# A change to a kernel

A Trainium2 kernel in raw Bass. Each change is traced through the code before it is run; then its result is given, and at the end why.

## The inputs

From the reference program:

~~~python
D_MODEL = 1024
BATCH = 1
SEQ = 512
DEPTH = 1
HEAD_DIM = 128
HEADS_PER_GROUP = 4
ATTN_GROUPS = ((128, 1), (512, 4), (2048, 16))
N_ATTN_GROUPS = len(ATTN_GROUPS)
ATTN_HEADS = HEADS_PER_GROUP * N_ATTN_GROUPS
ATTN_QK_WIDTH = ATTN_HEADS * HEAD_DIM
ATTN_OUT_WIDTH = HEADS_PER_GROUP * HEAD_DIM
BLOCK = 128
ROPE_THETA = 500000.0
ROPE_DIM = HEAD_DIM // 4
SSM_WIDTH = 512
SSM_GROUP = 16
SSM_GROUPS = SSM_WIDTH // SSM_GROUP
SSM_STATE = 64
DT_MIN = 0.001
DT_MAX = 0.1
D_FF = -(-8 * D_MODEL // (3 * 256)) * 256
PLE_DIM = 256
EPS = 1e-6
IN_WIDTH = 3 * ATTN_QK_WIDTH + SSM_WIDTH + 2 * D_MODEL
D_RNN = 1280
RNN_BLOCK = 64
N_RNN_BLOCKS = D_RNN // RNN_BLOCK
CONV_WIDTH = 4
LRU_C = 8.0
N_HEADS_MLA = 16
QK_NOPE = 64
QK_ROPE = 32
V_HEAD = 64
Q_LORA = 384
KV_LORA = 256
ROPE_THETA_2 = 10000.0
Q_BLOCK = 128
D_FF_2 = 2816
FFN_CONV = 3
D_IN = D_RNN + Q_LORA + KV_LORA + QK_ROPE + 2 * D_MODEL
_drawn_inputs = setup_inputs
def setup_inputs(seed=0):
    out = dict(first_inputs(seed))
    for name, value in second_inputs(seed + 1).items():
        if name != "x":
            out[name + "_2"] = value
    return out
def setup_inputs(seed=0):
    import zlib
    import numpy as np
    out = dict(_drawn_inputs(seed))
    spreads = {}
    factors = {'g_mix': 4.196,
     'a_re': 64.0,
     'a_im': 3.316,
     'log_dt': 3.399,
     'b_re': 4.681,
     'b_im': 4.644,
     'c_re': 4.599,
     'c_im': 4.662,
     'b_ada_2': 3.9,
     'norm1_g_2': 8.0,
     'conv_b_2': 7.179,
     'b_gate_a_2': 64.0,
     'b_gate_x_2': 59.294,
     'q_norm_g_2': 8.0,
     'w_uq_2': 2.888,
     'kv_norm_g_2': 8.0,
     'norm2_g_2': 8.0,
     'ffn_conv_b_2': 34.467,
     'final_g_2': 7.57}
    for name, (base, spread) in spreads.items():
        noise = np.random.default_rng([zlib.crc32(name.encode()), seed]).standard_normal(out[name].shape)
        drawn = base * np.exp(spread * noise) if base else spread * noise
        out[name] = __import__('jax').numpy.asarray(drawn.astype(out[name].dtype))
    for name, factor in factors.items():
        out[name] = (out[name] * factor).astype(out[name].dtype)
    return out
~~~

## The kernel

This version passes the check below. Parts that the changes do not touch are left out, as marked.

~~~python
import math
from contextlib import ExitStack
import numpy as np
import concourse.bass as bass
from concourse import mybir
F32 = mybir.dt.float32
F32R = mybir.dt.float32r
BF16 = mybir.dt.bfloat16
I32 = mybir.dt.int32
ALU = mybir.AluOpType
ACT = mybir.ActivationFunctionType
AX = mybir.AxisListType.X
ADD, SUB, MUL, MAX, MIN = ALU.add, ALU.subtract, ALU.mult, ALU.max, ALU.min
T = 512
CB = 8
W = CB * 128
NRAW, NHL = 4, 3
NTILE = 80
NCHUNK = 286
# ... lines 20 to 25 left out
SMALL = [("g_mix", 8), ("g_ffn", 8), ("g_final", 8), ("n1", 8), ("n2", 8), ("gf2", 8), ("b_ada", 48),
         ("convw", 40), ("convb", 10), ("ba", 10), ("bx", 10), ("lru", 10), ("qg", 3), ("kg", 2),
         ("fcw", 132), ("fcb", 44), ("dskip", 4), ("are", 16), ("aim", 16), ("ldt", 16),
# ... lines 29 to 32 left out
    SOFF[_n] = _o
    _o += _w
NSMALL = _o
HALF, S_N1, S_N2, S_GF = 94, 32, 40, 48
ST_M, ST_D, ST_1, ST_2, ST_R1, ST_R12, ST_V2, ST_K, ST_Q, ST_N3, ST_F, ST_SP, ST_MM, ST_MD = (
# ... lines 38 to 54 stand in the diff
class Counts:
    def __init__(self, nc, ctx):
        self.nc, self.ctx = nc, ctx
        self.sems, self.total, self.value, self.known = {}, {}, {}, None
    def sem(self, kind):
# ... lines 60 to 63 left out
    def sig(self, kind, *key, by=1):
        name = SHARED.get(kind, kind)
        n = self.total.get(name, 0) + by
        self.total[name] = n
        if (kind,) + key in self.value:
            raise ValueError(f"{kind} {key} twice")
        self.value[(kind,) + key] = n
        return self.sem(kind), by
    def at(self, kind, *key):
        if self.known is None:
            return self.sem(kind), 1
        return self.sem(kind), self.known[(kind,) + key]
# ... lines 76 to 83 left out
X_RAW = range(51, 59)
XG, RBS = [(22, 23), (24, 25), (26, 27), (28, 29), (67, 68), (69, 70), (71, 72), (73, 74)], 66
N1 = [(2 * k, 2 * k + 1) for k in range(8)]
U = range(16, 20)
# ... lines 88 to 93 left out
QT, KT, VT, VN, PT_, PR = (51, 54), (52, 55), (53, 56), (57, 58), (61, 62), (59, 60)
# ... lines 95 to 113 left out
QL, KL = [(49, 50), (30, 31), (72, 73)], [(32, 33), (47, 48)]
# ... lines 115 to 132 left out
def program(nc, blocks, wst, xT, pT, small, consts, pos1, pos2, cT, wadaT, bcmp, ccmp, gblk, spare, spare2, us, ys, out):
    ctx = ExitStack()
    with ctx:
        def sb(name, shape, dt=F32):
            return ctx.enter_context(nc.sbuf_tensor(name, shape, dt))
        raw = sb("raw", [128, NRAW * W])
        whi = sb("whi", [128, NHL * W], F32R)
        wlo = sb("wlo", [128, NHL * W], F32R)
        sm = sb("sm", [128, NSMALL])
        ident = sb("ident", [128, 128])
# ... lines 143 to 145 left out
        mod = sb("mod", [128, 48])
# ... lines 147 to 156 left out
        B = [ctx.enter_context(nc.psum_tensor(f"bank{i}", [128, 512], F32))[:, :] for i in range(8)]
        counts = Counts(nc, ctx)
        sig, at = counts.sig, counts.at
        def now(kind):
            return counts.sem(kind), counts.total[kind]
        def F(i, n=1):
            return tf[i] if n == 1 else wide[i]
        def R(i):
            return tr[i]
        def col(name, i=0, n=1):
            return sm[:, SOFF[name] + i:SOFF[name] + i + n]
        def half(ap, c):
            return ap[:, 256 * c:256 * c + 256].rearrange("p (i c) -> p i c", i=16)
        first, done = {}, {}
        def made(name, m):
            return at("blk", done[name, m])
        def chunk_at(name, m):
            return first.get((name, m), 0) // CB
        def on_pool(c):
            return first.get(("uq", 0), 10 ** 6) // CB <= c <= first.get(("pm", 2), 0) // CB
        def lo_at(c):
            return at("log" if on_pool(c) else "lov", c)
        m_prev, m_diag, m_blk = 0, 128, 256
        def prob(h, n):
            o = 1280 * (h % 2) + (1152, 896, 512, 0)[n]
            return wide[PM][:, o:o + (n + 1) * 128]
        def tensor(e):
            count = [0]
            def blk(name, k, m, bank, hi, lo, start, stop):
# ... lines 186 to 192 stand in the diff
                done[name, m] = n
                o = c % NHL * W + n % CB * 128
                e.matmul(bank, whi[:, o:o + 128], hi, start=start, stop=False)
                e.matmul(bank, whi[:, o:o + 128], lo, start=False, stop=False)
                e.matmul(bank, wlo[:, o:o + 128], hi, start=False, stop=stop).then_inc(*sig("blk", n))
            def proj(name, m, bank, ops, ks=None, k0=0, need=None):
                for k in range(len(ops)) if ks is None else ks:
                    if need:
                        e.wait_ge(*at("oplo", need, k))
                    hi, lo = ops[k]
                    blk(name, k0 + k, m, bank, R(hi), R(lo), k == 0, k == len(ops) - 1)
            def proj2(a, ma, ba, b, mb, bb, ops, need, k0=0):
                for k in range(len(ops)):
                    proj(a, ma, ba, ops, [k], k0, need)
                    proj(b, mb, bb, ops, [k], k0)
# ... lines 208 to 218 left out
            def total3(name, tmp, bank):
                e.wait_ge(*at("sq", name, 7))
                for j in range(4):
                    ins = e.matmul(bank[:, j:j + 1], F(tmp)[:, j * 128:(j + 1) * 128], ones[:, 0:1], start=False, stop=True,
                                   skip_group_check=True)
                ins.then_inc(*sig("tot", name))
            def busy(bank, n):
                for _ in range(n):
                    e.matmul(bank[:, 128:256], ones[:, :], ones[:, :], start=True, stop=True)
            def spread(name, dg, bank):
                e.wait_ge(*at("dg", name))
                e.matmul(bank, ones[:, :], F(dg), start=True, stop=True).then_inc(*sig("rb", name))
            def turn(bank, tile, n, kind, *key):
                for c in range(n):
# ... lines 233 to 247 stand in the diff
                if a < 12:
                    return at(("q_sb", "k_sb", "v_sb")[part], a)
                return at("gate", s - 36)
            def score(b, part):
                h, g = b // 3, b % 3
                q, k = F(QT[b % 2]), F(KT[b % 2])
                bank = B[2 + part]
                if part == 0:
                    e.wait_ge(*at("ropek", b))
                    if b == 0:
                        e.wait_ge(*at("masks"))
                    else:
                        e.wait_ge(*at("o_sb", b - 1))
                elif b >= 3:
                    e.wait_ge(*at("pt1", b - 3))
                if g == 0:
                    parts = [[(0, 0, 128, m_diag), (1, 128, 256, m_prev)], [(2, 0, 256, m_prev), (3, 256, 256, m_prev)]][part]
                else:
                    parts = [(n, n * 128, 128, m_diag if g == 1 else m_blk) for n in range(4)]
                for n, o, w, mo in parts:
                    k0 = (n - 1) * 128 if w == 256 else n * 128
                    e.matmul(bank[:, o:o + w], q[:, n * 128:(n + 1) * 128], k[:, k0:k0 + w], start=True, stop=False)
                    ins = e.matmul(bank[:, o:o + w], identb[:, :], maskb[:, mo:mo + w], start=False, stop=True)
                ins.then_inc(*sig("sc", b, part))
            def values(b):
                g = b % 3
                e.wait_ge(*at("pt1" if g == 0 else "pt0", b))
                vn, p0, p1 = F(VN[b % 2]), F(PT_[0]), F(PT_[1])
                for n in range(4):
                    if g:
                        src, keys = p0[:, n * 128:(n + 1) * 128], [n]
                    elif n < 2:
                        src, keys = p0[:, n * 128:(2 * n + 1) * 128], [0] if n == 0 else [0, 1]
                    else:
                        src, keys = p1[:, (n - 2) * 256:(n - 1) * 256], [n - 1, n]
# ... lines 283 to 286 left out
            def ssm_turn(j):
                e.wait_ge(*at("bl", j))
                if j:
                    e.wait_ge(*at("ssm_t", j - 1))
                for c in range(2):
                    turn(B[5 + c], BL[c], 4, "bTp", j, c)
            def ssm_direct(j):
                e.wait_ge(*at("cp", j))
                e.wait_ge(*at("brep", j, 1))
                if j:
                    e.wait_ge(*at("y4", j - 1))
# ... lines 298 to 303 left out
            def ssm_b(j):
                e.wait_ge(*at("bT", j, 1))
# ... lines 306 to 311 left out
            def ssm_c(j):
                e.wait_ge(*at("T", j, 3))
                e.wait_ge(*at("state", j))
# ... lines 315 to 320 left out
            def rows(kind, g):
                bank = B[2 + g]
                if kind:
                    e.wait_ge(*at("rows_sb", 0, g))
# ... lines 325 to 331 left out
            def share(h):
                if h == 0:
                    e.wait_ge(*at("wts"))
                    e.wait_ge(*at("sel_r"))
# ... lines 336 to 339 left out
            for a in range(17):
                b = a - 1
                att = 0 <= b < 12
# ... lines 343 to 345 left out
                for part in range(3):
                    s = 3 * a + part
                    m = part * 12 + a % 3 * 4 + a // 3 if a < 12 else 40 + s - 36
                    if a == 0 and part < 2:
                        if part == 0:
                            proj2("in", 0, B[0], "in", 12, B[1], N1, "n1")
# ... lines 352 to 358 stand in the diff
                    if att and part == 2 and b % 3 == 0:
                        e.wait_ge(*at("p", b, 1))
# ... lines 361 to 372 stand in the diff
                    if part == 1 and phase == 1:
                        ssm_direct(j)
                    if part == 1 and att:
                        e.wait_ge(*at("vn", b))
                        e.wait_ge(*at("p", b, 0))
                        turn(B[4], PR[0], 3 if b % 3 == 0 else 4, "ptr0", b)
                    if part == 2:
                        if att:
# ... lines 381 to 385 left out
                    if a == 13 and part < 2:
# ... lines 387 to 414 left out
            for hf in range(2):
# ... lines 416 to 422 left out
                for k in range(11):
                    if k == 0:
                        ba, bb = bank("h_fd", hf, 0), bank("h_fd", hf, 1)
                    e.wait_ge(*at("oplo", "fa", 11 * hf + k))
# ... lines 427 to 471 left out
            for hf in range(2):
                bs = [bank("uv_a" if j % 2 else "uv_v", hf, j) for j in range(4)]
                for k in range(2):
# ... lines 475 to 484 left out
                    hi, lo = KL[k]
# ... lines 486 to 659 left out
            for hf in range(2):
# ... lines 661 to 669 left out
                for k in range(11):
                    e.wait_ge(*at("oplo", "ua", 11 * hf + k))
# ... lines 672 to 681 left out
        def scalar(e):
            ready = [0]
            def prep(b):
                for c in range(ready[0], min(b // CB + 3, NCHUNK)):
                    e.wait_ge(*at("w%d" % (c % NRAW), c))
                    if c >= NHL:
                        e.wait_ge(*at("blk", CB * (c - NHL + 1) - 1))
                    e.activation(whi[:, c % NHL * W:(c % NHL + 1) * W], raw[:, c % NRAW * W:(c % NRAW + 1) * W],
                                 ACT.Copy).then_inc(*sig("hi", c))
                    ready[0] = c + 1
            def start_of(name, m):
                prep(first.get((name, m), 0))
            def square(name, k, src, acc, tmp, scale=1.0):
                if k > 2:
                    e.wait_ge(*at("acc", name, k - 2))
# ... lines 697 to 726 stand in the diff
            e.activation(F(RC1), F(44), ACT.Sin).then_inc(*sig("cos", 1))
            def exps(b, part):
                g = b % 3
                h = b // 3
                if g:
                    parts = [(n, n * 128, 128) for n in range(4)]
                else:
                    parts = [[(0, 0, 128), (1, 128, 256)], [(2, 0, 256), (3, 256, 256)]][part]
                e.wait_ge(*at("neg", b, part))
                for n, o, w in parts:
                    c = ST_D + g * 16 + n * 4 + h
                    ins = e.activation(F(PR[part])[:, o:o + w], B[2 + part][:, o:o + w], ACT.Exp, scale=SCALE,
                                       bias=scl[:, 4 * (b % 2) + n:4 * (b % 2) + n + 1], accum_out=stat[:, c:c + 1])
                ins.then_inc(*sig("p", b, part))
            def gate(j):
                e.wait_ge(*made("in", 40 + j))
                e.activation(F(GATE[j]), B[j % 2], ACT.Copy if j < 7 else ACT.Sigmoid).then_inc(*sig("gate", j))
            def rows(kind, g):
                e.wait_ge(*at("rows", kind, g))
                d = DIL[g]
                src = B[2 + g][0:4, :]
                src = src if d == 1 else src.rearrange("p (r l) -> p l r", r=d)
                e.activation(nat(F(ROWS[kind][g])[0:4, :], d), src, ACT.Copy).then_inc(*sig("rows_sb", kind, g))
# ... lines 750 to 752 left out
            def ssm_b(j):
                for c in range(2):
                    e.wait_ge(*at("bTp", j, c))
                    e.activation(F(BT[c]), B[5 + c], ACT.Copy).then_inc(*sig("bT", j, c))
            def ssm_again(j):
                e.wait_ge(*at("bl", j))
                for c in range(2):
                    src = F(BL[c]).rearrange("p (k r c) -> p k r c", k=4, r=4)[:, :, 0:1, :].to_broadcast([128, 4, 4, 32])
                    e.activation(F(BREP[c]).rearrange("p (k r c) -> p k r c", k=4, r=4), src, ACT.Copy).then_inc(
                        *sig("brep", j, c))
            def ssm_direct(j):
                e.wait_ge(*at("direct", j))
                t, b7 = (x.rearrange("p (k c) -> p k c", k=4) for x in (F(TT), B[7]))
                for r in range(4):
                    rs, o = slice(32 * r, 32 * r + 32), 32 * (3 - r)
                    e.activation(t[rs, :, o:128], b7[rs, :, 0:128 - o], ACT.Copy).then_inc(*sig("T", j, r))
            def ssm_y(j):
                e.wait_ge(*at("c", j))
                e.activation(F(Y4), B[7], ACT.Copy).then_inc(*sig("y4", j))
            for a in range(17):
                b = a - 1
                att = 0 <= b < 12
# ... lines 775 to 782 left out
                if 2 <= a <= 13:
                    d = DIL[(a - 2) % 3]
                    e.wait_ge(*at("pv", a - 2))
                    src = B[2] if d == 1 else B[2].rearrange("p (r l) -> p l r", r=d)
                    e.activation(nat(F(O[(a - 2) % 3][(a - 2) // 3]), d), src, ACT.Copy).then_inc(*sig("o_sb", a - 2))
                if 1 <= a <= 12:
                    d = DIL[b % 3]
                    e.wait_ge(*made("in", 24 + b % 3 * 4 + b // 3))
                    e.activation(perm(F(VT[b % 2]), d), nat(B[(3 * b + 2) % 2], d), ACT.Copy).then_inc(*sig("v_sb", b))
# ... lines 792 to 795 left out
                if a == 14:
                    for g in range(3):
                        e.wait_ge(*at("rel", g))
# ... lines 799 to 801 left out
                if a < 12:
                    d = DIL[a % 3]
                    start_of("in", 12 + m0)
                    e.wait_ge(*made("in", m0))
                    if a:
                        e.wait_ge(*at("ropek", a - 1))
                    e.activation(F(RN)[0:32, :], B[3 * a % 2][0:32, :], ACT.Copy).then_inc(*sig("qn", a))
                    e.activation(perm(F(QT[a % 2]), d), nat(B[3 * a % 2], d), ACT.Copy).then_inc(*sig("q_sb", a))
# ... lines 810 to 1114 left out
            for m in range(8):
                if m >= 2:
                    start_of("pm", m)
                e.wait_ge(*at("gmla", m))
# ... lines 1119 to 1132 left out
            for k in range(8):
                e.wait_ge(*at("w", "n3", k))
                e.activation(R(N1[k][0]), F(CU[k % 3]), ACT.Identity, bias=mod[:, 24 + k:25 + k]).then_inc(*sig("ophi", "n3", k))
            prep(first.get(("up", 0), 0) + 8)
            p = 0
            for hf in range(2):
                for m in range(11 * hf, 11 * hf + 11):
# ... lines 1140 to 1144 left out
                    e.wait_ge(*made("up", m))
                    if m >= 3:
                        e.wait_ge(*at("oplo", "ua", m - 3))
                    e.activation(F(CG[m % 3]), B[p % 4], ACT.Identity, bias=col("fcb", m), scale=col("fcw", 88 + m)).then_inc(
# ... lines 1149 to 1153 left out
                    e.wait_ge(*made("up", 22 + m))
                    e.activation(F(CU[m % 3]), B[(p + 1) % 4], ACT.Identity, bias=col("fcb", 22 + m),
                                 scale=col("fcw", 110 + m)).then_inc(*sig("cv1", m))
# ... lines 1157 to 1169 left out
        def vector(e):
            ready = [0]
            def prep(b):
                for c in range(ready[0], min(b // CB + 3, NCHUNK)):
                    ready[0] = c + 1
                    if not on_pool(c):
                        h = c % NHL * W
                        e.wait_ge(*at("hi", c))
                        e.tensor_tensor(wlo[:, h:h + W], raw[:, c % NRAW * W:(c % NRAW + 1) * W], whi[:, h:h + W].bitcast(F32),
                                        SUB).then_inc(*sig("lov", c))
            def start_of(name, m):
                prep(first.get((name, m), 0))
            def then(ins):
                ins.then_inc(*sig("dve", counts.total.get("dve", 0)))
                e.wait_ge(*now("dve"))
            def add_up(name, k, acc, tmp):
# ... lines 1186 to 1188 left out
                e.tensor_tensor(F(acc), F(acc), F(tmp[k % 2]), ADD).then_inc(*sig("acc", name, k))
            def variance(name, bank, width, so):
                e.wait_ge(*at("tot", name))
                e.tensor_scalar(stat[:, so:so + 4], bank[:, 0:4], 1.0 / width, 1e-6, MUL, ADD).then_inc(*sig("var", name))
            def diagonal(name, so, tile):
                e.wait_ge(*at("rstd", name))
                e.tensor_tensor(F(tile).rearrange("p (j c) -> p j c", j=4), ident[:, :].unsqueeze(1).to_broadcast([128, 4, 128]),
                                stat[:, so:so + 4].unsqueeze(2).to_broadcast([128, 4, 128]), MUL).then_inc(*sig("dg", name))
# ... lines 1197 to 1203 stand in the diff
                        e.wait_ge(*at("oplo", name, k - 3))
                    if k < n:
                        e.scalar_tensor_tensor(out=F(w[k % len(w)]), in0=F(src[k]), scalar=g(k), in1=rb, op0=MUL,
# ... lines 1207 to 1214 stand in the diff
                        e.wait_ge(*at("oplo", name, k - 3))
                    if k < 8:
                        e.scalar_tensor_tensor(out=F(w[k % 3]), in0=F(HS[k]), scalar=scl[:, so + k:so + k + 1], in1=rb, op0=MUL,
                                               op1=MUL).then_inc(*sig("w", name, k))
                    if k:
                        hi, lo = ops[k - 1]
                        e.wait_ge(*at("ophi", name, k - 1))
                        e.scalar_tensor_tensor(out=R(lo), in0=F(w[(k - 1) % 3]), scalar=mod[:, sh + k - 1:sh + k],
                                               in1=R(hi).bitcast(F32), op0=ADD, op1=SUB).then_inc(*sig("oplo", name, k - 1))
            def sincos(kind, src, tmp):
                then(e.tensor_scalar(tmp, src, 1.0 / (2 * math.pi), MAGIC, MUL, ADD))
                then(e.tensor_scalar(tmp, tmp, MAGIC, None, SUB))
                for c in (TWO_PI_1, TWO_PI_2, TWO_PI_3):
                    then(e.scalar_tensor_tensor(out=src, in0=tmp, scalar=-c, in1=src, op0=MUL, op1=ADD))
                e.tensor_scalar(src, src, PI_IN, -PI_IN, MIN, MAX).then_inc(*sig(kind, 0))
                e.wait_ge(*at(kind, 0))
                then(e.tensor_scalar(tmp, src, HALF_PI, 2 * math.pi, ALU.is_gt, MUL))
                then(e.scalar_tensor_tensor(out=tmp, in0=src, scalar=HALF_PI, in1=tmp, op0=ADD, op1=SUB))
                e.tensor_scalar(tmp, tmp, PI_IN, -PI_IN, MIN, MAX).then_inc(*sig(kind, 1))
            e.memset(ones[:, :], 1.0).then_inc(*sig("ones"))
            e.memset(scl[:, HALF:HALF + 1], -0.5).then_inc(*sig("half"))
            pv = [F(PP)[:, 16 * i:16 * i + 16] for i in range(32)]
# ... lines 1237 to 1276 stand in the diff
            then(e.tensor_scalar(F(RS1), F(RS1), col("sg1"), None, MUL))
            def decay():
                then(e.tensor_tensor(x_, are, dt, MUL))
                then(e.tensor_scalar(x_, x_, 1.0 / 256, None, MUL))
                then(e.tensor_scalar(e_, x_, 1.0 / 720, 1.0 / 120, MUL, ADD))
# ... lines 1282 to 1285 left out
                for _ in range(8):
# ... lines 1287 to 1318 left out
            def step_powers():
# ... lines 1320 to 1335 left out
                e.tensor_scalar(F(CCP)[:, 256:512], F(CCP)[:, 256:512], -1.0, None, MUL).then_inc(*sig("lam"))
            def rope(a):
                d = DIL[a % 3]
                n, w = F(RN)[0:64, :], F(RW2)[0:64, :]
                e.wait_ge(*at("k_sb", a))
# ... lines 1341 to 1349 left out
            def top(b, part):
                h, g = b // 3, b % 3
                bank = B[2 + part]
                e.wait_ge(*at("sc", b, part))
                if g:
                    then(e.tensor_reduce(stat[:, ST_M + g * 16 + h:ST_M + g * 16 + 16:4], bank.rearrange("p (n c) -> p n c", n=4),
                                         AX, MAX))
                    n0, n1 = 0, 4
                else:
                    n0, n1 = 2 * part, 2 * part + 2
# ... lines 1360 to 1376 left out
                    e.tensor_tensor(F(W2), B[5], F(EI), MUL).then_inc(*sig("ssm_t", j))
# ... lines 1378 to 1380 left out
            def ssm_scan(j):
                e.tensor_tensor_scan(F(W1), F(DEC), F(GR), 0.0, MUL, ADD)
                e.tensor_tensor_scan(F(W2), F(DEC), F(GI), 0.0, MUL, ADD).then_inc(*sig("scan", j))
            def ssm_y(j):
                e.wait_ge(*at("yj%d" % j, 3))
                e.scalar_tensor_tensor(out=F(YJ[j]), in0=F(U[j]), scalar=col("dskip", j), in1=F(YJ[j]), op0=MUL, op1=ADD).then_inc(
                    *sig("yt", j))
            def relative():
                m0, m1, m2 = (F(s)[0:4, :] for s in ROWS[0])
                mx = F(MX)[0:4, :]
                e.wait_ge(*at("rows_sb", 1, 2))
                then(e.tensor_tensor(mx, m0, m1, MAX))
                then(e.tensor_tensor(mx, mx, m2, MAX))
                for g in range(3):
                    s = F(ROWS[0][g])[0:4, :]
                    e.tensor_tensor(s, s, mx, SUB).then_inc(*sig("rel", g))
            def weights():
# ... lines 1398 to 1410 left out
                e.wait_ge(*at("share0"))
# ... lines 1412 to 1416 left out
                ins.then_inc(*sig("wts"))
# ... lines 1418 to 1425 left out
            for a in range(17):
                b = a - 1
                att = 0 <= b < 12
# ... lines 1429 to 1453 left out
                if att and b % 3 == 0:
# ... lines 1455 to 1464 left out
                    combine(1)
                if a == 16:
                    low("at", 2, F(O[0][2]), *AT[2])
                if a < 12:
# ... lines 1469 to 1476 stand in the diff
                if phase == 1:
                    ssm_scan(j)
                if a == 15:
                    combine(2)
                    low("at", 0, F(O[0][0]), *AT[0])
                if a == 16:
                    low("at", 3, F(O[0][3]), *AT[3])
                    for y in range(4):
                        low("y", y, F(U[y]), *Y_OP[y])
            prep(first.get(("in", 55), 0))
            prep(first.get(("ap", 0), 0) + 8)
            for m in range(8):
# ... lines 1489 to 1491 left out
                e.wait_ge(*made("ap", m))
                e.tensor_tensor(F(GATE[m]), F(GATE[m]), B[m % 4], MUL).then_inc(*sig("ap", m))
            for m in range(8):
# ... lines 1495 to 1500 left out
                e.wait_ge(*made("ga", m))
# ... lines 1502 to 1509 left out
            for m in range(8):
# ... lines 1511 to 1513 left out
                e.wait_ge(*made("out", m))
# ... lines 1515 to 1531 left out
            def table3():
# ... lines 1533 to 1538 left out
                e.tensor_tensor(a_, a_, lru, MIN).then_inc(*sig("lru_a"))
# ... lines 1540 to 1562 left out
                e.scalar_tensor_tensor(out=scl[:, S_N1:S_N1 + 8], in0=mod[:, 8:16], scalar=1.0, in1=col("n1", 0, 8), op0=ADD, op1=MUL)
# ... lines 1564 to 1831 left out
            for hf in range(2):
# ... lines 1833 to 1851 left out
                for m in range(8):
# ... lines 1853 to 1856 left out
                    e.wait_ge(*made("dn", (hf, m)))
# ... lines 1858 to 1862 left out
            e.wait_ge(*at("rb", "fin"))
            for k in range(8):
                e.scalar_tensor_tensor(out=F(HS[k]), in0=F(HS[k]), scalar=col("gf2", k), in1=B[7], op0=MUL, op1=MUL).then_inc(
                    *sig("fin", k))
        def gpsimd(e):
            ready = [0]
            def prep(b):
                for c in range(ready[0], min(b // CB + 3, NCHUNK)):
                    ready[0] = c + 1
                    if on_pool(c):
                        h = c % NHL * W
                        e.wait_ge(*at("hi", c))
                        e.tensor_tensor(wlo[:, h:h + W], raw[:, c % NRAW * W:(c % NRAW + 1) * W], whi[:, h:h + W].bitcast(F32),
                                        SUB).then_inc(*sig("log", c))
            def start_of(name, m):
                prep(first.get((name, m), 0))
            def root(name, so):
                e.wait_ge(*at("var", name))
                st = stat[:, so:so + 4]
                e.tensor_tensor(st, st, scl[:, HALF:HALF + 1].to_broadcast([128, 4]), ALU.pow).then_inc(*sig("rstd", name))
            def then(ins):
                ins.then_inc(*sig("pool", counts.total.get("pool", 0)))
                e.wait_ge(*now("pool"))
# ... lines 1886 to 1889 left out
            e.memset(F(CP, 3)[:, 0:1280], 0.0).then_inc(*sig("bz"))
# ... lines 1891 to 1894 left out
            def square():
# ... lines 1896 to 1898 left out
                e.tensor_tensor(cur_r, u1, u2, SUB)
                then(e.tensor_tensor(cur_i, nxt, nxt, ADD))
            def powers(R_, I_, bits):
                e.memset(R_[:, :, 0:1], 1.0)
                then(e.memset(I_[:, :, 0:1], 0.0))
                for b in range(bits):
# ... lines 1905 to 1908 left out
                    ci = cur_i.unsqueeze(2).to_broadcast([128, 16, n])
                    e.tensor_tensor(w1, R_[:, :, 0:n], cr, MUL)
                    then(e.tensor_tensor(w2, I_[:, :, 0:n], ci, MUL))
                    then(e.tensor_tensor(R_[:, :, n:2 * n], w1, w2, SUB))
                    e.tensor_tensor(w1, R_[:, :, 0:n], ci, MUL)
# ... lines 1914 to 1919 stand in the diff
            then(e.tensor_copy(cur_i, sn))
# ... lines 1921 to 1928 stand in the diff
            def product(j, n0, n, src, dst, conjugate):
                pairs = slice(4 * j, 4 * j + 4)
                t = [F(SW[x // 2])[:, 256 * (x % 2):256 * (x % 2) + 64 * n].rearrange("p (k n c) -> p k n c", k=4, n=n)
                     for x in range(4)]
                l_re, l_im = (x[:, n0:n0 + n, pairs].rearrange("p n k -> p k n").unsqueeze(3).to_broadcast([128, 4, n, 16])
                              for x in lam)
                s_re, s_im = (x[:, pairs, :].unsqueeze(2).to_broadcast([128, 4, n, 16]) for x in src)
# ... lines 1936 to 1939 left out
                for hf in range(2):
                    rs, o = slice(64 * hf, 64 * hf + 64), 16 * hf
                    d_re, d_im = (x[rs, :, n0:n0 + n, o:o + 16] for x in dst)
                    e.tensor_tensor(d_re, t[0][rs], t[1][rs], ADD if conjugate else SUB)
# ... lines 1944 to 1947 left out
            def ssm_bl(j):
                dst = [F(x).rearrange("p (k n c) -> p k n c", k=4, n=4) for x in BL]
                if j == 0:
                    e.wait_ge(*at("lam"))
                    e.wait_ge(*at("bz"))
                else:
                    e.wait_ge(*at("bTp", j - 1, 1))
                    e.wait_ge(*at("brep", j - 1, 1))
# ... lines 1956 to 1959 left out
                product(j, 1, 3, bb, dst, False).then_inc(*sig("bl", j))
                e.wait_ge(*at("bl", j))
            def ssm_cp(j):
                dst = [F(CP, 3)[:, 640 * c:640 * c + 640].rearrange("p (k n c) -> p k n c", k=4, n=5) for c in range(2)]
                src = [half(F(CCP), 0), half(F(CCP), 1)]
                e.wait_ge(*at("rot", j))
# ... lines 1966 to 1971 left out
                product(j, 1, 4, src, dst, True).then_inc(*sig("cp", j))
                e.wait_ge(*at("cp", j))
            def ssm_out(j):
# ... lines 1975 to 1980 left out
                else:
                    e.wait_ge(*at("y4", j - 1))
                    e.wait_ge(*at("ysd", j - 1))
                e.wait_ge(*at("scan", j))
# ... lines 1985 to 1989 left out
                e.tensor_tensor(h2, w3, w2, ADD).then_inc(*sig("state", j))
            def rotation(j):
# ... lines 1992 to 2011 left out
                e.memset(scl[:, 17:18], 0.0).then_inc(*sig("rot", j))
            ssm_bl(0)
            for j in range(4):
                if j:
                    ssm_bl(j)
                    ssm_out(j - 1)
                    e.wait_ge(*at("state", j - 1))
                rotation(j)
                ssm_cp(j)
            e.wait_ge(*at("brep", 3, 1))
# ... lines 2022 to 2024 left out
            e.memset(R(SHARE[2])[0:64, :].bitcast(F32), 0.0).then_inc(*sig("share0"))
# ... lines 2026 to 2035 left out
            e.tensor_tensor(stat[:, ST_R1:ST_R1 + 4], stat[:, ST_R1:ST_R1 + 4], scl[:, HALF:HALF + 1].to_broadcast([128, 4]),
                            ALU.pow).then_inc(*sig("rstd", "r1"))
            prep(first.get(("in2", 0), 0) + 8)
            for m in range(2, 24):
                start_of("in2", m)
                if 3 <= m <= 12:
                    i = m - 3
                    e.wait_ge(*at("lru_i", i))
                    e.tensor_tensor(F(XX[i]), F(XX[i]), F(XC[i]), MUL).then_inc(*sig("lru_ix", i))
# ... lines 2045 to 2047 left out
                if m in (18, 19):
                    for i in range(5 * (m - 18), 5 * (m - 17)):
                        e.wait_ge(*at("lru_b", i))
                        e.wait_ge(*at("lru_q", i))
                        e.tensor_tensor(F(XX[i]), F(XX[i]), F(XC[i]), MUL).then_inc(*sig("lru_x", i))
            prep(first.get(("out2", 0), 0))
            prep(first.get(("up", 0), 0))
            root("n3", ST_N3)
            prep(CB * NCHUNK)
            root("fin", ST_F)
        def sync(e):
            ready = [0]
            def chunks(n):
                for c in range(ready[0], min(n, NCHUNK)):
                    ready[0] = c + 1
                    if c >= NRAW:
                        e.wait_ge(*lo_at(c - NRAW))
                    e.dma_start(raw[:, c % NRAW * W:(c % NRAW + 1) * W], wst[c]).then_inc(*sig("w%d" % (c % NRAW), c, by=16))
# ... lines 2066 to 2074 stand in the diff
            chunks(4)
            e.dma_start(F(43).bitcast(I32), pos1[:, :]).then_inc(*sig("pos1", by=16))
            chunks(5)
            e.dma_start(F(64), consts[:, 0:512]).then_inc(*sig("cst", by=16))
            e.dma_start(F(45), bcmp[:, :]).then_inc(*sig("bcmp", by=16))
            e.dma_start(F(CCP), ccmp[:, :]).then_inc(*sig("ccmp", by=16))
            def load_u(j):
                e.wait_ge(*at("us%d" % j))
                if j:
                    e.wait_ge(*at("c", j - 1))
                src = us[j].rearrange("(k q) (r c) -> q k r c", k=4, r=4)
                for r in range(4):
                    e.dma_start(F(U4)[32 * r:32 * r + 32, :].rearrange("q (k c) -> q k c", k=4), src[:, :, 3 - r, :]).then_inc(
                        *sig("u4", j, r, by=16))
            until("in", 0)
            for j in range(4):
                e.wait_ge(*at("u", j))
                e.dma_start(us[j], F(U[j])).then_inc(*sig("us%d" % j, by=16))
            until("in", 25)
            e.wait_ge(*at("sin", 1))
            load_u(0)
            for j in range(4):
                if j == 3:
                    until("in", 43)
                    e.wait_ge(*at("sc", 11, 0))
                    e.dma_start(F(SELP)[0:64, :], consts[0:64, 640:1152]).then_inc(*sig("selp", by=16))
                until("in", (3 * j + 6) % 3 * 4 + (3 * j + 6) // 3 if j < 2 else 40 + 9 * (j - 2))
                e.wait_ge(*at("y4", j))
                e.dma_start(ys[j], F(Y4)).then_inc(*sig("ysd", j, by=16))
# ... lines 2104 to 2107 left out
                src = ys[j].rearrange("(i q) (k c) -> q i k c", i=4, k=4)
                for k in range(4):
                    e.dma_start(dst[32 * k:32 * k + 32], src[:, :, k, :]).then_inc(*sig("yj%d" % j, k, by=16))
            until("ap", 7)
            for k in range(2):
                e.dma_start(F(P_RAW[k]), pT[k]).then_inc(*sig("pT%d" % k, by=16))
            for k in range(8):
                e.dma_start(F(HS[k]), xT[k]).then_inc(*sig("h%d" % k, 0, by=16))
            until("pp", 0)
            e.wait_ge(*made("ga", 7))
            e.dma_start(F(POS2).bitcast(I32), pos2[:, :]).then_inc(*sig("pos2", by=16))
            until("pp", 7)
            e.wait_ge(*at("rb", "n2"))
            e.dma_start(F(CR, 2), cT[:, :]).then_inc(*sig("cT", by=16))
            for m in range(48):
# ... lines 2123 to 2131 left out
                e.dma_start(F(WADA[m % 3], 2), wadaT[m]).then_inc(*sig("wa%d" % (m % 3), m, by=16))
            until("pg", 1)
            e.wait_ge(*made("fd", (1, 7)))
            for i in range(5):
                e.dma_start(F(GW[i]), gblk[i]).then_inc(*sig("gw", i, by=16))
            for k in range(8):
                until("in2", 3 + k)
                e.wait_ge(*at("x2", k))
                e.dma_start(spare[k], F(HS[k])).then_inc(*sig("h%d" % k, 1, by=16))
            for m in range(8):
# ... lines 2142 to 2144 left out
                e.dma_start(spare2[m], F(GRNN[m])).then_inc(*sig("sp%d" % m, 0, by=16))
            until("uq", 8)
            for m in range(5):
                e.wait_ge(*at("sp%d" % m, 0))
                e.dma_start(F(GR2[m]), spare2[m]).then_inc(*sig("sp%d" % m, 1, by=16))
            until("pm", 2)
            e.wait_ge(*at("msc", 15, 0))
            for m in range(5, 8):
                e.wait_ge(*at("sp%d" % m, 0))
                e.dma_start(F(GR2[m]), spare2[m]).then_inc(*sig("sp%d" % m, 1, by=16))
            e.wait_ge(*at("mpv", 15, 3))
            for k in range(8):
                e.wait_ge(*at("h%d" % k, 1))
                e.dma_start(F(HS[k]), spare[k]).then_inc(*sig("h%d" % k, 2, by=16))
            chunks(NCHUNK)
            for k in range(8):
                e.wait_ge(*at("fin", k))
                e.dma_start(out[k], F(HS[k])).then_inc(*sig("io%d" % k, 1, by=16))
# ... lines 2163 to 2165 left out
        for engine in (tensor, scalar, vector, gpsimd, sync):
            engine(dry)
        counts.start()
        with nc.Block() as block:
            @block.tensor
            def _(e):
                tensor(e)
            @block.scalar
            def _(e):
                scalar(e)
            @block.vector
            def _(e):
                vector(e)
            @block.gpsimd
            def _(e):
                gpsimd(e)
            @block.sync
            def _(e):
# ... lines 2184 to 2187 left out
def lay_out(x):
# ... lines 2189 to 2192 left out
    parts = dict(
        g_mix=columns(x["g_mix"], 8), g_ffn=columns(x["g_ffn"], 8), g_final=columns(x["g_final"], 8),
        n1=columns(x["norm1_g_2"], 8), n2=columns(x["norm2_g_2"], 8), gf2=columns(x["final_g_2"], 8),
# ... lines 2196 to 2219 left out
    for c, (bn, cn) in enumerate((("b_re", "c_re"), ("b_im", "c_im"))):
        for g in range(32):
            i, half = g // 2, g % 2
# ... lines 2223 to 2257 left out
def kernel(**inputs):
# ... lines 2259 to 2264 left out
    wst = nc.dram_tensor("wst", (NCHUNK, 128, CB * 128), F32, kind="ExternalInput").ap()
# ... lines 2266 to 2268 left out
    us = nc.dram_tensor("us", (4, 128, T), F32, kind="Internal").ap()
    ys = nc.dram_tensor("ys", (4, 128, T), F32, kind="Internal").ap()
    blocks = []
    program(nc, blocks, wst, spare=spare, spare2=spare2, us=us, ys=ys, out=out, **args)
# ... lines 2273 to 2276 left out
~~~

## The check

Each version is built for the chip and then run in the instruction-level simulator with its race detector on. The run must end, and the outputs must be finite and agree with the reference within bounds. A version can fail by a data race, a semaphore race, a deadlock, NaN or inf, wrong values, a read of memory that it has not written, or a refusal by the build. The simulator fills memory that was never written with NaN and refuses most reads of bytes that still belong to an earlier tile.

## Change 1, to the kernel above

~~~diff
--- before.py
+++ after.py
@@ -38,17 +38,17 @@
     0, 48, 96, 100, 104, 108, 112, 116, 120, 124, 128, 132, 202, 218)
 SHARED = {}
 for _sem, _kinds in {
-        "copied": "rb_sb bT ple lat grnn uv_a gmla rows_sb sel_r vn T y4 brep qn q_sb kn k_sb v_sb",
+        "copied": "hi_a u_raw rb_sb bT ple lat grnn uv_a gmla rows_sb sel_r vn T y4 brep qn q_sb kn k_sb v_sb",
         "sigmoids": "gate gsig gb_s pg_s lru_r lru_i grnn_s gmla_s",
         "tables": "dt sin cos lru_z cr gelu rex",
         "lru_act": "lru_t lru_e lru_q",
-        "angles": "ang ang1 ang2 rel wts lru_a mod pow bpad masks",
+        "angles": "lo_a ang ang1 ang2 rel wts lru_a mod pow bpad masks",
         "residual": "h_out h_fd h_pg h_o2 h_dn x2 fin",
         "gated": "ap ga_ev mg fu_ev pr_ev mg2_ev mg2 ua",
         "lru_dve": "lru_m lru_b lru_h conv krsh kr_set",
-        "ssm_pool": "rot bz bl cp state pow share0", "lru_pool": "lru_ix lru_x",
+        "ssm_pool": "u rot bz bl cp state pow share0", "lru_pool": "lru_ix lru_x",
         "roped": "ropes ropeq ropek",
-        "ssm_dve": "ssm_t scan yt lam u",
+        "ssm_dve": "ssm_t scan yt lam",
         "turned": "bTp vtr ptr0 ptr1 rows"}.items():
     for _kind in _kinds.split():
         SHARED[_kind] = _sem
@@ -186,7 +186,9 @@
                 n = count[0]
                 count[0] += 1
                 c = n // CB
-                if n % CB == 0:
+                if n == 0:
+                    e.wait_ge(*at("lo_a"))
+                elif n % CB == 0 or n == 4:
                     e.wait_ge(*lo_at(c))
                 blocks[n:n + 1] = [(name, k, m[1] if type(m) is tuple else m)]
                 first.setdefault((name, m), n)
@@ -233,15 +235,15 @@
                     ins = e.transpose(bank[:, c * 128:(c + 1) * 128], F(tile)[:, c * 128:(c + 1) * 128], ident[:, :])
                 ins.then_inc(*sig(kind, *key))
             e.wait_ge(*at("ones"))
-            for _ in range(9):
+            for _ in range(24):
                 e.matmul(B[7][:, 0:128], ones[:, :], ones[:, :], start=True, stop=True)
             for k in range(8):
                 e.wait_ge(*at("oplo", "xg", k))
                 for j in range(4):
                     proj("in", 36 + j, B[4 + j], XG, [k])
-                if k == 4:
+                if k == 5:
                     total("n1", 59, B[2])
-                if k == 5:
+                if k == 6:
                     spread("n1", 60, B[3])
             def free_a(s):
                 a, part = s // 3, s % 3
@@ -352,7 +354,7 @@
                         continue
                     e.wait_ge(*free_a(s - 2))
                     proj("in", m, B[s % 2], N1, range(4))
-                    if att and part == 0:
+                    if att and part == 0 and b:
                         score(b, 0)
                     if att and part == 1 and b % 3 == 0:
                         score(b, 1)
@@ -361,12 +363,14 @@
                         turn(B[3], PR[1], 4, "ptr1", b)
                     proj("in", m, B[s % 2], N1, range(4, 8))
                     if part == 0:
+                        if b == 0:
+                            score(0, 0)
                         if att:
                             e.wait_ge(*at("v_sb", b))
                             if b:
                                 e.wait_ge(*at("pt0", b - 1))
                             else:
-                                e.wait_ge(*at("u", 3))
+                                e.wait_ge(*at("u_raw", 3))
                             turn(B[4], VT[b % 2], 4, "vtr", b)
                     if part == 1 and phase == 0:
                         ssm_turn(j)
@@ -697,30 +701,45 @@
                 e.activation(F(acc if k == 0 else tmp[k % 2]), src, ACT.Square, scale=scale).then_inc(*sig("sq", name, k))
             e.wait_ge(*at("small"))
             e.activation(F(PP)[:, 0:16], col("ldt", 0, 16), ACT.Exp).then_inc(*sig("dt"))
-            prep(-2 * CB)
+            e.wait_ge(*at("sp0", "w"))
+            e.activation(whi[:, 0:512], raw[:, 0:512], ACT.Copy).then_inc(*sig("hi_a"))
             for k in range(9):
                 if k < 8:
                     e.wait_ge(*at("io%d" % k, 0))
                     e.activation(R(XG[k][0]), F(X_RAW[k]), ACT.Copy, scale=col("g_mix", k)).then_inc(*sig("ophi", "xg", k))
-                if k == 1:
+                if k == 0:
+                    e.wait_ge(*at("w0", 0))
+                    e.activation(whi[:, 512:W], raw[:, 512:W], ACT.Copy).then_inc(*sig("hi", 0))
+                    ready[0] = 1
+                if k == 3:
                     e.wait_ge(*at("ang", 0))
                     e.activation(F(PP)[:, 80:96], F(PP)[:, 48:64], ACT.Sin).then_inc(*sig("sin", 0))
                     e.wait_ge(*at("ang", 1))
                     e.activation(F(PP)[:, 96:112], F(PP)[:, 64:80], ACT.Sin).then_inc(*sig("cos", 0))
-                if k in (2, 4):
+                if k in (2, 4, 6):
                     prep(4 * k - 2 * CB)
                 if k:
                     square("n1", k - 1, F(X_RAW[k - 1]), 59, (60, 61))
-            prep(CB)
+            prep(3 * CB)
             def halves(name, n, w, ops):
                 for k in range(n):
                     e.wait_ge(*at("w", name, k))
                     e.activation(R(ops[k][0]), F(w[k % len(w)]), ACT.Copy).then_inc(*sig("ophi", name, k))
-                    if name == "n1" and k in (1, 5):
-                        prep((k // 4 + 2) * CB)
+                    if name == "n1":
+                        if k == 0:
+                            e.activation(F(RBS).rearrange("p (r c) -> p c r", r=4), B[3].rearrange("p (c r) -> p c r", r=4),
+                                         ACT.Copy).then_inc(*sig("rb_sb"))
+                        elif k in (1, 3, 4, 6):
+                            u_raw((0, 0, None, 1, 2, None, 3)[k])
+                        elif k in (2, 5):
+                            prep((k // 3 + 4) * CB)
+            def u_raw(j):
+                e.wait_ge(*made("in", 36 + j))
+                e.activation(F(U[j]).rearrange("p (r c) -> p c r", r=4), B[4 + j].rearrange("p (c r) -> p c r", r=4),
+                             ACT.Copy).then_inc(*sig("u_raw", j))
+            e.wait_ge(*at("rb", "n1"))
             halves("n1", 8, (62, 63, 65), N1)
-            e.activation(F(RBS), B[3], ACT.Copy).then_inc(*sig("rb_sb"))
-            prep(4 * CB)
+            prep(first.get(("in", 24), 0))
             e.wait_ge(*at("ang1", 0))
             e.activation(F(RS1), F(43), ACT.Sin).then_inc(*sig("sin", 1))
             e.wait_ge(*at("ang1", 1))
@@ -1197,7 +1216,7 @@
             def low(name, k, src, hi, lo):
                 e.wait_ge(*at("ophi", name, k))
                 e.tensor_tensor(R(lo), src, R(hi).bitcast(F32), SUB).then_inc(*sig("oplo", name, k))
-            def scaled(name, n, src, g, rb, w, ops):
+            def scaled(name, n, src, g, rb, w, ops, ahead=()):
                 e.wait_ge(*at("rb", name))
                 for k in range(n + 1):
                     if 3 <= k < n:
@@ -1207,8 +1226,8 @@
                                                op1=MUL).then_inc(*sig("w", name, k))
                     if k:
                         low(name, k - 1, F(w[(k - 1) % len(w)]), *ops[k - 1])
-                    if name == "n1" and k in (2, 6):
-                        prep((k // 4 + 2) * CB)
+                    if k in ahead:
+                        prep((ahead.index(k) + 4) * CB)
             def modulated(name, rb, w, ops, so, sh):
                 for k in range(9):
                     if 3 <= k < 8:
@@ -1237,40 +1256,39 @@
             dt, x_, e_, ang, tmp, sn, cs, mag, bre, bim, nr, den, zre, zim, u1, u2, _, _, nxt_r, nxt_i, mag4 = pv[:21]
             lam = [F(HIGH)[:, 256 + 80 * c:336 + 80 * c].rearrange("p (n i) -> p n i", n=5) for c in range(2)]
             are, aim = col("are", 0, 16), col("aim", 0, 16)
-            e.wait_ge(*at("dt"))
-            then(e.tensor_tensor(ang, aim, dt, MUL))
-            sincos("ang", ang, tmp)
-            prep(-2 * CB)
+            e.wait_ge(*at("hi_a"))
+            e.tensor_tensor(wlo[:, 0:512], raw[:, 0:512], whi[:, 0:512].bitcast(F32), SUB).then_inc(*sig("lo_a"))
             for k in range(8):
                 hi, lo = XG[k]
                 e.wait_ge(*at("ophi", "xg", k))
                 e.scalar_tensor_tensor(out=R(lo), in0=F(X_RAW[k]), scalar=col("g_mix", k), in1=R(hi).bitcast(F32), op0=MUL,
                                        op1=SUB).then_inc(*sig("oplo", "xg", k))
-                if k in (2, 4):
+                if k == 0:
+                    e.wait_ge(*at("hi", 0))
+                    e.tensor_tensor(wlo[:, 512:W], raw[:, 512:W], whi[:, 512:W].bitcast(F32), SUB).then_inc(*sig("lov", 0))
+                    ready[0] = 1
+                if k == 1:
+                    e.wait_ge(*at("dt"))
+                    then(e.tensor_tensor(ang, aim, dt, MUL))
+                    sincos("ang", ang, tmp)
+                if k in (2, 4, 6):
                     prep(4 * k - 2 * CB)
                 if k >= 2:
                     add_up("n1", k - 1, 59, (60, 61))
             add_up("n1", 7, 59, (60, 61))
-            prep(CB)
+            prep(2 * CB)
             variance("n1", B[2], 1024, ST_1)
-            e.wait_ge(*at("ident"))
-            diagonal("n1", ST_1, 60)
-            scaled("n1", 8, X_RAW, lambda k: col("g_mix", k), B[3], (62, 63, 65), N1)
             e.wait_ge(*at("pos1"))
             then(e.tensor_copy(F(RS1), F(43).bitcast(I32)))
             then(e.tensor_scalar(F(43), F(RS1), col("if1"), None, MUL))
+            e.wait_ge(*at("ident"))
+            diagonal("n1", ST_1, 60)
+            prep(3 * CB)
+            scaled("n1", 8, X_RAW, lambda k: col("g_mix", k), B[3], (62, 63, 65), N1, (3, 6))
             sincos("ang1", F(43), F(44))
             e.wait_ge(*at("cst"))
             e.tensor_copy(identb[:, :], F(64)[:, 0:128])
             e.tensor_copy(maskb[:, :], F(64)[:, 128:512]).then_inc(*sig("masks"))
-            def u_out(j):
-                e.wait_ge(*made("in", 36 + j))
-                if j == 0:
-                    e.wait_ge(*at("rb_sb"))
-                e.tensor_tensor(F(U[j]).rearrange("p (r c) -> p c r", r=4), B[4 + j].rearrange("p (c r) -> p c r", r=4),
-                                F(RBS).rearrange("p (c r) -> p c r", r=4), MUL).then_inc(*sig("u", j))
-            u_out(0)
-            u_out(1)
             start_of("in", 24)
             e.wait_ge(*at("sin", 1))
             e.wait_ge(*at("cos", 1))
@@ -1469,8 +1487,6 @@
                     start_of("in", 24 + m0)
                     rope(a)
                     if a == 0:
-                        u_out(2)
-                        u_out(3)
                         decay()
                 else:
                     start_of("in", 42 + 3 * (a - 12))
@@ -1914,6 +1930,12 @@
                     then(e.tensor_tensor(w2, I_[:, :, 0:n], cr, MUL))
                     e.tensor_tensor(I_[:, :, n:2 * n], w1, w2, ADD)
                     square()
+            e.wait_ge(*at("half"))
+            root("n1", ST_1)
+            e.wait_ge(*at("rb_sb"))
+            for j in range(4):
+                e.wait_ge(*at("u_raw", j))
+                e.tensor_tensor(F(U[j]), F(U[j]), F(RBS), MUL).then_inc(*sig("u", j))
             e.wait_ge(*at("sin", 0))
             e.wait_ge(*at("cos", 0))
             e.tensor_copy(cur_r, cs)
@@ -1921,8 +1943,6 @@
             square()
             square()
             powers(lr, li, 4)
-            e.wait_ge(*at("half"))
-            root("n1", ST_1)
             powers(hr, hi_, 3)
             lam = [F(HIGH)[:, 256 + 80 * c:336 + 80 * c].rearrange("p (n i) -> p n i", n=5) for c in range(2)]
             bb = [half(F(BB), 0), half(F(BB), 1)]
@@ -2066,9 +2086,12 @@
             def until(name, m):
                 chunks(chunk_at(name, m) + 6)
             e.dma_start(sm[:, :], small[:, :]).then_inc(*sig("small", by=16))
-            chunks(1)
+            e.dma_start(raw[:, 0:512], wst[0][:, 0:512]).then_inc(*sig("sp0", "w", by=16))
             for k in range(8):
                 e.dma_start(F(X_RAW[k]), xT[k]).then_inc(*sig("io%d" % k, 0, by=16))
+                if k == 0:
+                    e.dma_start(raw[:, 512:W], wst[0][:, 512:W]).then_inc(*sig("w0", 0, by=16))
+                    ready[0] = 1
                 if k in (2, 4):
                     chunks(k // 2 + 1)
             e.dma_start(ident[:, :], consts[:, 0:128]).then_inc(*sig("ident", by=16))
~~~

### Trace

1. Hunks in order.
- SHARED: `hi_a u_raw rb_sb` on "copied" (ACT), `lo_a` on "angles" (DVE), `u` moves from "ssm_dve" to "ssm_pool".
- `blk`: n=0 waits `lo_a`; n=4 and multiples of 8 wait `lo_at(c)`.
- PE warm-up 9 to 24 matmuls into B[7]; `total` at k=5 (B[2]), `spread` at k=6 (B[3]).
- `score(0, 0)` moves behind the second half of the projection; `turn(B[4], ...)` waits `u_raw` 3 instead of `u` 3.
- ACT: chunk 0 split into columns 0:512 and 512:1024; Sin moves to k=3; more `prep`; `rb_sb` copy permuted and earlier; new `u_raw` copies B[4+j] to U[j].
- DVE: `scaled` gains `ahead`; chunk 0 low split; angle work at k=1; pos1 work before `diagonal`; `u_out` removed.
- Pool: `root("n1")` first, then U[j] *= RBS, signalling `u`.
- SP: chunk 0 in two DMAs, `sp0 "w"` and `w0 0`.

2. Split chunk. Blocks 0..3 read whi/wlo columns 0..511; block 0 waits `lo_a`, which follows `hi_a`, which follows `sp0 "w"`. Block 4 waits `lov 0`, which follows `hi 0`, which follows `w0 0`. The reload of raw slot 0 (chunk 4) waits `lov 0`; DVE issues it after `lo_a`, and ACT's `hi 0` after `hi_a`. The overwrite of whi slot 0 (chunk 3) waits blk 7. Covered.

3. Semaphore `sp0`. Kind "sp0" now gets 16 for "w", then keys 0 and 1 take 32 and 48 from the dry pass. The next increment comes much later, after PE progress that depends on the first wait. No ambiguity at 16. `w0`: chunk 0 at 16, chunk 4 only after `lov 0`.

4. Shared semaphores. `u` is now incremented by Pool only, on "ssm_pool". `hi_a`, `u_raw`, `rb_sb` by ACT only; `lo_a` by DVE only. Each semaphore keeps one producer engine.

5. Which chunks PE needs. Each k of the xg loop uses 4 blocks, n=4k..4k+3, chunk k//2: chunks 0..3. `prep(b)` covers c < b//8+3. ACT: k=2 `prep(-8)` gives c<2; k=4 `prep(0)` gives c<3; k=6 `prep(8)` gives c<4, and c=3 waits blk 8·(3−3+1)−1 = 7, the end of k=1. DVE does the same at k=2, 4, 6. PE k=6 (n=24) needs `lov 3`, signalled at DVE k=6. Available without a cycle.

6. SP for these chunks. k=2 `chunks(2)`, k=4 `chunks(3)`, then ident, `chunks(4)`, pos1, `chunks(5)` (c=4 waits `lov 0`), cst, bcmp, ccmp, then `until("in", 0)`. Block ("in",0) is first at n=32, chunk 4, so `chunks(10)`: c=5 waits `lov 1`, c=6 `lov 2`, c=7 `lov 3`, c=8 `lov 4`, c=9 `lov 5`.

7. ACT after the loop. `square` 7 is issued, then `prep(24)` gives c<6: c=4 waits blk 15 (k=3), c=5 waits blk 23 (end of k=5 projections, issued before `total`). Then ACT waits `rb n1`. The body of `total` is left out; `total3` suggests a wait that needs `sq` 7, issued before these preps. No cycle.

8. DVE after the loop. `prep(16)` gives c<5 (`hi 4`, available). `variance` waits `tot`; PE reaches `total` after k=5, needing chunk 2 and `oplo xg 5`. Then pos1 copy, `diagonal` waits `rstd`. Pool waits `half`, then `var`: supplied. PE k=6 projections, then `spread` waits `dg`: supplied. DVE `prep(24)` c=5 waits `hi 5`: supplied in step 7.

9. `halves`/`scaled`. ACT k=0: `ophi 0`, `rb_sb`. k=1: `u_raw(0)` waits blk of ("in",36), n=28, PE k=7 after `spread`, chunk 3 ready. k=2: `prep((0+4)·8=32)` gives c<7; c=6 waits w2 and blk 31, the end of PE k=7. k=5: `prep(40)` gives c<8; c=7 waits blk 8·5−1 = 39. Blocks 32..39 are `proj2("in",0,..,"in",12,..,N1,"n1")` k=0..3, needing `oplo n1 0..3` and chunk 4. DVE: k=3 issues w3, low 2, `prep(32)` waits `hi 6` (ACT k=2, done); k=4 waits `oplo 1`, issues w4, low 3 needing `ophi 3` (ACT k=3 before k=5). So blk 39 arrives; w5 at DVE k=5 also. DVE k=6 `prep(40)` waits `hi 7`: supplied. The index tuple gives j=0,1,2,3 at k=1,3,4,6.

10. ACT `prep(first["in",24])`. proj2 takes n=32..47, so ("in",24) is n=48: c<9; c=8 waits blk 47, needing `oplo n1 7`, which DVE issues at k=8 after `ophi 7`. Chunk 8 load waits `lov 4`. Closed.

11. SP stall on `u`. After chunk 9 (`lov 5`) SP waits `u` j. Pool needs `rb_sb` and `u_raw` 0..3, all from ACT's `halves`, needing only chunks up to 7. No cycle; Pool's later wait on `sin 0` is long met.

12. Values. Old: U view "p (r c) -> p c r" times B and RBS both in natural order. New: U and RBS both stored with the same permutation, multiplied flat. Same product. Pool operands are SBUF only, as the Trainium skill page "PSUM — Partial Sum Buffer" requires.

13. PSUM bank B[3]. That page states that two engines on one bank and quadrant at once collide, read against read included. The `rb_sb` copy reads B[3] on ACT at k=0 of `halves`, after `w n1 0`. DVE's `scalar_tensor_tensor(... in1=rb ...)` reads B[3] for k=0..7. DVE issues w0, then w1 with no wait between: w1 starts as w0 ends, ACT's `ophi 0` starts on `w 0`, and the `rb_sb` copy follows it. DVE meanwhile finishes w1, passes `ophi 0`, issues low 0 and w2, which reads B[3]. No DVE line waits `rb_sb` now, and ACT waits only on `w 0`. So ACT's read of B[3] is unordered against w1 and w2. In the earlier version the copy stood after all of `halves`, behind `w n1 7`, the last DVE read. That ordering is removed. This is a bank conflict that nothing closes.

14. Banks B[4..7]. `u_raw(j)` waits the last block into B[4+j]; blocks after it go to other banks. Rewrites of B[4] wait `u_raw 3`. B[5], B[6] by `ssm_turn` wait `bl`, which Pool issues after all `u_raw`. B[7] `ssm_direct` waits `cp`, later still. B[2] in `score(0,0)` follows `ropek 0` on DVE, after `variance`.

15. Tiles. F(43) and RS1 writes moved before `diagonal`, behind `pos1`; the number of RS1 is left out. U (16..19) is written after blk 28+; RBS = 66 is outside XG. Tile 60 for `diagonal` follows `tot` via `variance`. No finding on printed lines.

16. Weighing. No deadlock in steps 5–11 and no value change. The one fault is step 13: ACT and DVE reading B[3] unordered on every schedule. Both are reads, so a byte-level detector could let it through, but the bank rule counts it. Forecast: a PSUM bank conflict reported as a data race.

Verdict before the run: it fails with a data race (chance of passing: 30 in 100).

### Result

The version failed with a data race.

~~~text
PsumBankConflict: PSUM bank conflict (core 0): Activation READ(bank3) and the earlier DVE READ(bank3) both use PSUM bank 3, partitions 0-31, and nothing orders them: the earlier instruction is DVE instruction #40 and engine Activation is only synchronized with DVE instructions through #39.
Prior Instruction I-11633 : DVE TensorScalarPtr out=[dt.float32@tile63_set:[[512, 128], [1, 512]]] in=[dt.float32@tile52_set:[[512, 128], [1, 512]], dt.float32@sm_set+1:[[413, 128], [1, 1]], dt.float32@bank3_set:[[512, 128], [1, 512]]] op0=AluOpType.mult reverse0=False op1=AluOpType.mult reverse1=False apply_transpose=False is_tensor_scalar_addr=False is_scalar_tensor_tensor=True is_tensor_tensor_scan=False negate_second_output=False  update:S[s_w]++1
Current Instruction I-9110 : ACT Activation out=[dt.float32@tile66_set:[[512, 128], [1, 128], [128, 4]]] in=[dt.float32@bank3_set:[[512, 128], [1, 512]], 0, 1, 0] func=ActivationFunctionType.Copy  update:S[s_copied]++1
~~~

## Trying a fix

Step 13 found it: Activation I-9110, the `rb_sb` copy, reads bank3. DVE #40, I-11633, writes tile63, so it is w1. Waiting on `w n1 0` orders Activation only through #39. A repair must keep the copy apart from every DVE read of bank3; copying before w0 does so.

~~~diff
--- before.py
+++ after.py
@@ -727,8 +727,5 @@
                     e.activation(R(ops[k][0]), F(w[k % len(w)]), ACT.Copy).then_inc(*sig("ophi", name, k))
                     if name == "n1":
-                        if k == 0:
-                            e.activation(F(RBS).rearrange("p (r c) -> p c r", r=4), B[3].rearrange("p (c r) -> p c r", r=4),
-                                         ACT.Copy).then_inc(*sig("rb_sb"))
-                        elif k in (1, 3, 4, 6):
+                        if k in (1, 3, 4, 6):
                             u_raw((0, 0, None, 1, 2, None, 3)[k])
                         elif k in (2, 5):
@@ -739,4 +736,6 @@
                              ACT.Copy).then_inc(*sig("u_raw", j))
             e.wait_ge(*at("rb", "n1"))
+            e.activation(F(RBS).rearrange("p (r c) -> p c r", r=4), B[3].rearrange("p (c r) -> p c r", r=4),
+                         ACT.Copy).then_inc(*sig("rb_sb"))
             halves("n1", 8, (62, 63, 65), N1)
             prep(first.get(("in", 24), 0))
@@ -1285,4 +1284,5 @@
             diagonal("n1", ST_1, 60)
             prep(3 * CB)
+            e.wait_ge(*at("rb_sb"))
             scaled("n1", 8, X_RAW, lambda k: col("g_mix", k), B[3], (62, 63, 65), N1, (3, 6))
             sincos("ang1", F(43), F(44))
~~~

Activation copies B[3] after `rb n1` and before `halves`; DVE waits `rb_sb` before w0, so their reads of the bank are ordered. The copy needs no `w`, and Activation's preceding `prep(3 * CB)` needs nothing that DVE issues after the new wait, so no cycle forms. The counts on "copied" stay consistent because the dry pass takes them from the new order. A later reuse of tile 66 or RS1 in left-out lines could still show a hidden race, which is the main doubt. Chance of passing: 70 in 100.

The patched version passed the check.

The pass confirms that reading `B[3]` for `rb_sb` before w0, with DVE waiting on `rb_sb`, removes the conflict and closes no cycle; the patched version was not run on a chip. It cures the fault. DVE now holds w0 back until the copy is done, and the copy no longer stands inside `halves`. In change 1 it was w1 and w2 that could overlap the copy, since the copy already stood behind `w n1 0`. The doubt about tile 66 and RS1 rested on left-out lines; the check reported nothing there.

## Why change 1 failed

The rule comes from the Trainium skill page "PSUM — Partial Sum Buffer": two engines may not access one bank and quadrant at once, read against read included. In the passing kernel the copy stood after `halves`, behind the wait on `w n1 7`, the signal of the last DVE read of `B[3]` in `scaled`. By the same page, on a chip an overlap of these reads raises `PSUM_COLLISION` and colliding readers mostly get wrong data; no chip run was made.

The trace in hindsight. Step 13 decided it, and it holds. The first result settles the doubt in step 16: the detector counts two reads of one bank. Step 7 guessed the wait in `total` from `total3`, and step 8 rested on it; step 3 rested on the left-out `sem` and the dry pass; step 15 left the tile number of RS1 open. The first run stopped at the conflict. The patched version ran to the end with values within bounds, which agrees with steps 5 to 12, though its wait on `rb_sb` was not part of what they traced.

To carry over. When an access to a PSUM bank is moved, or a wait that ordered it is dropped, list every access to the same bank and quadrant by the other engines, reads included, and find the wait that orders each one against it.
